# A change to a kernel

A Trainium2 kernel in raw Bass. Each change is traced through the code before it is run; then its result is given, and at the end why.

## The inputs

From the reference program:

~~~python
D_MODEL = 1024
BATCH = 1
SEQ = 1024
DEPTH = 1
DEC_BATCH = 8
DEC_SEQ = 16
PAST_LEN = 1024
CHUNK = 64
D_MIX = D_MODEL
D_ATTN = D_MIX // 2
D_POOL = D_MIX - D_ATTN
HEAD_DIM = 64
N_Q_HEADS = D_ATTN // HEAD_DIM
N_KV_HEADS = 2
Q_PER_KV = N_Q_HEADS // N_KV_HEADS
D_KV = N_KV_HEADS * HEAD_DIM
WINDOW = 128
WIN_CHUNKS = WINDOW // CHUNK
ROPE_THETA = 10000.0
POOL_WINDOWS = (2, 4, 8, 16)
N_POOL_GROUPS = len(POOL_WINDOWS)
POOL_GROUP = D_POOL // N_POOL_GROUPS
POOL_HIST = max(POOL_WINDOWS) - 1
D_IN = D_ATTN + 2 * D_KV + D_ATTN + D_POOL + D_POOL
LN_EPS = 1e-5
DN_ALPHA = (2 * DEPTH) ** 0.25
DN_BETA = (8 * DEPTH) ** -0.25
NEG_INF = -1e30
kernel_name = "hybrid_swa_sink_pool_streaming_step"
_drawn_inputs = setup_inputs
def setup_inputs(seed: int = 0) -> dict:
    key = jax.random.key(seed)
    ks = jax.random.split(key, 16)
    f32 = jnp.float32
    rows = min(WINDOW, PAST_LEN)
    nrm = lambda k, s, sc: jax.random.normal(k, s, f32) * sc
    w_in = nrm(ks[7], (DEPTH, D_MODEL, D_IN), D_MODEL ** -0.5)
    v0 = D_ATTN + D_KV
    w_in = w_in.at[:, :, v0:v0 + D_KV].multiply(DN_BETA)
    return {
        "x_prompt": nrm(ks[0], (BATCH, SEQ, D_MODEL), 1.0),
        "x_sample": nrm(ks[1], (DEC_BATCH, DEC_SEQ, D_MODEL), 1.0),
        "cache_k": nrm(ks[2], (DEPTH, DEC_BATCH, rows, N_KV_HEADS, HEAD_DIM), 1.0),
        "cache_v": nrm(ks[3], (DEPTH, DEC_BATCH, rows, N_KV_HEADS, HEAD_DIM), DN_BETA),
        "state_pool": nrm(ks[4], (DEPTH, DEC_BATCH, POOL_HIST, D_POOL), 1.0),
        "c_prompt": nrm(ks[5], (BATCH, D_MODEL), 1.0),
        "c_sample": nrm(ks[6], (DEC_BATCH, D_MODEL), 1.0),
        "w_ada": nrm(ks[8], (DEPTH, D_MODEL, 3 * D_MODEL), 0.5 * D_MODEL ** -0.5),
        "b_ada": nrm(ks[9], (DEPTH, 3 * D_MODEL), 0.02),
        "w_in": w_in,
        "attn_sinks": nrm(ks[10], (DEPTH, N_Q_HEADS), 0.5),
        "w_pool": nrm(ks[11], (DEPTH, N_POOL_GROUPS, POOL_GROUP, POOL_GROUP), POOL_GROUP ** -0.5),
        "pool_scale": 1.0 + nrm(ks[12], (DEPTH, D_POOL), 0.1),
        "w_out": nrm(ks[13], (DEPTH, D_MIX, D_MODEL), DN_BETA * D_MIX ** -0.5),
        "ln_g": 1.0 + nrm(ks[14], (DEPTH, D_MODEL), 0.05),
        "ln_b": nrm(ks[15], (DEPTH, D_MODEL), 0.02),
    }
def setup_inputs(seed=0):
    import zlib
    import numpy as np
    out = dict(_drawn_inputs(seed))
    spreads = {}
    factors = {'state_pool': 5.01, 'attn_sinks': 8.0, 'pool_scale': 8.0, 'ln_b': 2.869}
    for name, (base, spread) in spreads.items():
        noise = np.random.default_rng([zlib.crc32(name.encode()), seed]).standard_normal(out[name].shape)
        drawn = base * np.exp(spread * noise) if base else spread * noise
        out[name] = __import__('jax').numpy.asarray(drawn.astype(out[name].dtype))
    for name, factor in factors.items():
        out[name] = (out[name] * factor).astype(out[name].dtype)
    return out
~~~

## The kernel

This version passes the check below. Parts that the changes do not touch are left out, as marked.

~~~python
import concourse.bass as bass
from concourse import mybir
import numpy as np
F32 = mybir.dt.float32
F32R = mybir.dt.float32r
ALU = mybir.AluOpType
ACT = mybir.ActivationFunctionType
AX = mybir.AxisListType
P = 128
D = 1024
SEQ = 1024
NSEQ = 8
LS = 16
TOK = SEQ + NSEQ * LS
KT = D // P
TILES = TOK // P
NCH = 3
CW = TOK // NCH
PW2 = SEQ - 2 * CW
HD = 64
QB = 64
NQ = 16
WIN = 128
HIST = 15
NSP = NSEQ // 2
NSTEP = NQ + NSP
ALPHA = float(2.0 ** 0.25)
EPS = 1e-5
SCALE = HD ** -0.5
UE = HIST + SEQ
UW = UE + NSEQ * (HIST + LS)
UB = (UW + 7) // 8 * 8
ADA = [0, 2, 1, 3, 4, 5]
K_BLK, V_BLK = 0, 1
GA_BLK = [2, 3, 4, 5]
Q_BLK = [6, 7, 8, 9]
GROUPS = [3, 2, 1, 0]
U_BLK = [10 + 2 * GROUPS.index(g) for g in range(4)]
GP_BLK = [11 + 2 * GROUPS.index(g) for g in range(4)]
NBLK = 18
RAW = 4
XS = 6
KVS = 4
# ... lines 44 to 60 left out
UNITS = unit_list()
NU = len(UNITS)
BLOCK_OF = {"k": [K_BLK], "v": [V_BLK], "ga": GA_BLK, "q": Q_BLK, "u": U_BLK, "gp": GP_BLK}
def block_of(n):
    kind, j, _ = UNITS[n]
    return BLOCK_OF[kind][j] if kind in BLOCK_OF else None
LAST_UNIT = {block_of(n): n for n in range(NU) if block_of(n) is not None}
FIRST_UNIT = {block_of(n): n for n in reversed(range(NU)) if block_of(n) is not None}
LAST_PROJ = max(LAST_UNIT.values())
FREED_BY_ACT = ("v", "u", "r")
def freed_count(n):
    act = UNITS[n][0] in FREED_BY_ACT
    return act, sum((UNITS[m][0] in FREED_BY_ACT) == act for m in range(n + 1))
def count(kinds, n):
    return sum(UNITS[m][0] in kinds for m in range(n + 1))
def unit_index(kind, j, c):
    return UNITS.index((kind, j, c))
GATES = [n for n in range(NU) if UNITS[n][0] in ("ga", "gp")]
PLACES = [n for n in range(28, LAST_PROJ) if block_of(n) is not None] + [NU + m for m in range(2 * TILES)]
SLOTS = {PLACES[(5 * s) // 4]: [s] for s in range(NSTEP + 2)}
def keys_of(i):
    if i >= NQ:
        return WIN, LS
    nk = min(i + 1, 3) * QB
    return min(nk, WIN), max(nk - WIN, 0)
def seconds(i):
    return sum(keys_of(s)[1] > 0 for s in range(i + 1))
def hybrid_step(nc, x_all, cT_d, bT_d, w_ada, w_in, w_out, w_pool, pscale_d, sinkp_d, sinks_d, kcT, vc, kc_tail, vc_tail,
                histT, ln_g, ln_b, ident_d, sel_d, ebc_d, brow_d, cos_d, sin_d,
                y_out, kT_out, vT_out, upT_out, usT_out, kcT_out, vc_out):
    top = [nc.sbuf_base + 31 & ~31]
    def place(name, shape, dt=F32, at=None):
        size = 4
        for s in shape[1:]:
            size *= s
        if at is None:
            at = top[0]
            top[0] = (at + size + 31) & ~31
        return nc.alloc_sbuf_tensor_at(name, shape, dt, offset=at)
    def region(size):
        at = top[0]
        top[0] = (at + size + 31) & ~31
        return at
    r_h = region(2 * KT * TOK * 4)
    h_hi = place("h_hi", [P, KT, TOK], F32R, at=r_h)
    h_lo = place("h_lo", [P, KT, TOK], F32R, at=r_h + KT * TOK * 4)
# ... lines 107 to 109 left out
    xnT = place("xnT", [P, KT, TOK], at=r_mx)
# ... lines 111 to 116 left out
    wada = [place(f"wada{i}", [P, KT, 512], at=r_h + o * TOK * 4) for i, o in enumerate((0, KT, KT // 2, KT + KT // 2))]
# ... lines 118 to 184 left out
    rden = place("rden", [P, 2, 4])
    invc = place("invc", [P, HIST])
    fix = place("fix", [P, HIST])
    proj_ps = nc.alloc_psum_tensor("proj_ps", [P, 3, 512], F32)
    s_ps = nc.alloc_psum_tensor("s_ps", [P, 2, 512], F32)
    t_ps = nc.alloc_psum_tensor("t_ps", [P, 2, 512], F32)
    o_ps = nc.alloc_psum_tensor("o_ps", [P, 512], F32)
    sem = nc.alloc_semaphore
    ld_c = sem("ld_c"); ld_id = sem("ld_id"); ld_small = sem("ld_small"); ld_cs = sem("ld_cs"); ld_brow = sem("ld_brow")
    ld_ada = [sem(f"ld_ada{i}") for i in range(4)]
    ld_late = sem("ld_late")
    ld_x = [sem(f"ld_x{i}") for i in range(XS)]
    ld_w = [sem(f"ld_w{i}") for i in range(RAW)]
    ld_kv = [sem(f"ld_kv{i}") for i in range(KVS)]
    ld_hist = sem("ld_hist"); ld_ln = sem("ld_ln")
    ld_xf = [sem(f"ld_xf{i}") for i in range(2)]
    st_y = [sem(f"st_y{i}") for i in range(2)]
    st_u = sem("st_u"); st_misc = sem("st_misc"); st_k = sem("st_k"); st_v = sem("st_v")
    ada_done = sem("ada_done"); sel_done = sem("sel_done"); xt_done = sem("xt_done"); unit_done = sem("unit_done")
    vt_done = sem("vt_done"); s_done = sem("s_done"); t_done = sem("t_done"); pv_done = sem("pv_done"); y_done = sem("y_done")
    thc_done = sem("thc_done"); xn_done = sem("xn_done"); ada_evac = sem("ada_evac"); xte_a = sem("xte_a")
    hhi_done = sem("hhi_done"); whi_done = sem("whi_done"); act_free = sem("act_free"); th_done = sem("th_done")
    exp_done = sem("exp_done"); es_done = sem("es_done"); pt1_done = sem("pt1_done"); mhi_done = sem("mhi_done"); yn_done = sem("yn_done")
    dve_step = sem("dve_step"); c_done = sem("c_done"); stats_done = sem("stats_done"); xte_v = sem("xte_v"); mod_done = sem("mod_done")
    hx_done = sem("hx_done"); hlo_v = sem("hlo_v"); dve_free = sem("dve_free"); rope_done = sem("rope_done"); mg_done = sem("mg_done")
    d_done = sem("d_done"); max_done = sem("max_done"); p_done = sem("p_done"); pt2_done = sem("pt2_done"); mix_done = sem("mix_done")
    vte_done = sem("vte_done"); mlo_v = sem("mlo_v"); mlo_p = sem("mlo_p"); r_done = sem("r_done"); g_done = sem("g_done"); wlo_v = sem("wlo_v"); consts_v = sem("consts_v")
    pool_step = sem("pool_step"); rstd_done = sem("rstd_done"); wlo_done = sem("wlo_done"); hlo_p = sem("hlo_p"); sum_done = sem("sum_done")
    yb_done = sem("yb_done")
    def cols(c):
        return slice(CW * c, CW * (c + 1))
    block = nc.Block()
    with block as block:
        @block.sync
        def _(sp):
            sp.dma_start(cT[:], cT_d).then_inc(ld_c, 16)
            def load_ada(a):
                sp.dma_start(wada[a][:], w_ada[ADA[a]]).then_inc(ld_ada[a], 16)
            def load_x(t):
                if t >= XS:
                    sp.wait_ge(xt_done, 2 * (t - XS + 1))
                sp.dma_start(xs[:, t % XS, :], x_all[t]).then_inc(ld_x[t % XS], 16)
            def load_w(b):
                if b >= RAW:
                    sp.wait_ge(whi_done, b - RAW + 1)
                    sp.wait_ge(wlo_done, b - RAW + 1)
                sp.dma_start(w_raw[:, b % RAW], w_in[b]).then_inc(ld_w[b % RAW], 16)
            def load_w_out(k):
                b = NBLK + k
                sp.wait_ge(whi_done, b - RAW + 1)
                if k < RAW:
                    sp.wait_ge(wlo_done, b - RAW + 1)
                elif k % 2 == 0:
                    sp.wait_ge(wlo_v, (k - RAW) // 2 + 1)
                else:
                    sp.wait_ge(wlo_done, NBLK + (k - RAW) // 2 + 1)
                sp.dma_start(wo_raw[:, b % RAW], w_out[k]).then_inc(ld_w[b % RAW], 16)
            def load_kv(p):
                pair = slice(2 * p, 2 * p + 2)
                sp.dma_start(Ks[:, p], kcT[pair].rearrange("s p t -> p s t")).then_inc(ld_kv[p], 16)
                sp.dma_start(Vs[:, p], vc[pair].rearrange("s p d -> p s d")).then_inc(ld_kv[p], 16)
            def samples_u():
                return uext[:, UE:UW].rearrange("p (s t) -> p s t", t=HIST + LS)
            def load_history(s):
                if s == 0:
                    sp.wait_ge(rope_done, 15)
                else:
                    sp.wait_ge(d_done, s)
                    sp.wait_ge(st_u, 32 * s)
                sp.dma_start(samples_u()[:, :, 0:HIST], histT[GROUPS[s]]).then_inc(ld_hist, 16)
            def store_u(s):
                g = GROUPS[s]
                sp.wait_ge(act_free, freed_count(unit_index("u", g, NCH - 1))[1])
                sp.dma_start(upT_out[g], uext[:, UE - HIST:UE]).then_inc(st_u, 16)
                sp.dma_start(usT_out[g], samples_u()[:, :, LS:HIST + LS]).then_inc(st_u, 16)
            load_ada(0)
            load_x(0)
            sp.dma_start(ident[:], ident_d).then_inc(ld_id, 16)
            sp.dma_start(sel[:], sel_d).then_inc(ld_id, 16)
            sp.dma_start(bT[:], bT_d).then_inc(ld_id, 16)
            load_x(1)
            load_x(2)
            load_ada(1)
            load_w(0)
            load_w(1)
            load_ada(2)
            load_ada(3)
            load_x(3)
            load_x(4)
            load_x(5)
            sp.dma_start(cosT[:], cos_d).then_inc(ld_cs, 16)
            sp.dma_start(sinT[:], sin_d).then_inc(ld_cs, 16)
            load_x(6)
            load_x(7)
            load_x(8)
            load_w(2)
            sp.dma_start(ebc[:], ebc_d).then_inc(ld_small, 16)
            sp.dma_start(wp[:], w_pool).then_inc(ld_small, 16)
            sp.dma_start(psc[:], pscale_d).then_inc(ld_small, 16)
            sp.dma_start(skp[:], sinkp_d).then_inc(ld_small, 16)
            sp.dma_start(sks[:], sinks_d).then_inc(ld_small, 16)
            load_w(3)
            sp.wait_ge(xt_done, 2 * TILES)
            sp.dma_start(wada_late[:], w_ada[ADA[4]]).then_inc(ld_late, 16)
            load_w(4)
            sp.wait_ge(ada_done, 5)
            sp.dma_start(wada_late[:], w_ada[ADA[5]]).then_inc(ld_late, 16)
            load_w(5)
            sp.wait_ge(ada_evac, 6)
# ... lines 294 to 342 left out
            for half in range(2):
                w = slice(512 * half, 512 * (half + 1))
                sp.wait_ge(yb_done, TILES + half)
                sp.dma_start(y_out[last][:, w], yr[:, last % 2, w]).then_inc(st_y[last % 2], 16)
            sp.wait_ge(st_y[0], 16 * (TILES // 2 + 2))
            sp.wait_ge(st_y[1], 16 * (TILES // 2))
            sp.wait_ge(st_k, 16)
            sp.wait_ge(st_v, 16)
            sp.wait_ge(st_u, 32 * 4)
            sp.wait_ge(st_misc, 16 * 2)
        @block.tensor
        def _(pe):
            def ada(a):
                if a < 4:
                    w = wada[a]
                    pe.wait_ge(ld_ada[a], 16)
                else:
                    w = wada_late
                    pe.wait_ge(ld_late, 16 * (a - 3))
                if a == 0:
                    pe.wait_ge(c_done, 1)
                if a >= 2:
                    pe.wait_ge(ada_evac, a - 1)
                for k in range(KT):
                    g = 32 * (k % 4)
                    mm = pe.matmul(s_ps[g:g + 32, a % 2, :], cpad[:, k, :], w[:, k, :], start=(k < 4), stop=(k >= 4), tile_position=(0, g))
                mm.then_inc(ada_done, 1)
            def select(a):
                pe.wait_ge(ada_evac, a + 1)
                if a:
                    pe.wait_ge(mod_done, a)
                for m in range(4):
                    mm = pe.matmul(o_ps[:, 9 * m:9 * m + 9], part[:, a % 2, P * m:P * (m + 1)], sel[:], start=True, stop=True)
                mm.then_inc(sel_done, 1)
            def x_transpose(t):
                pe.wait_ge(xn_done, t + 1)
                if t == 0:
                    pe.wait_ge(ld_id, 48)
                for h in range(2):
                    if t:
                        pe.wait_ge(xte_a if h else xte_v, t)
                    for k in range(4):
                        mm = pe.transpose(t_ps[:, h, P * k:P * (k + 1)], xs[:, t % XS, P * (4 * h + k):P * (4 * h + k + 1)], ident[:])
                    mm.then_inc(xt_done, 1)
            def wait_bank(n):
                if n >= 3:
                    act, v = freed_count(n - 3)
                    pe.wait_ge(act_free if act else dve_free, v)
            def unit(n, slices=range(KT)):
                kind, j, c = UNITS[n]
                bank = proj_ps[:, n % 3, :]
                if slices[0] == 0:
                    wait_bank(n)
                if kind == "z":
                    pe.wait_ge(d_done, GROUPS.index(j) + 1)
                    pe.wait_ge(ld_small, 80)
                    dd = sB if j % 2 == 0 else sA
                    mm = pe.matmul(bank[:, 0:CW], wp[:, j, :], dd[:, cols(c)], start=True, stop=True)
                elif kind == "r":
                    pe.wait_ge(ld_brow, 16)
                    mm = pe.matmul(bank[:], ebc[:, j, :], part[:, c, :], start=True, stop=True)
                else:
                    b = block_of(n)
                    w = b % 2
                    if n == FIRST_UNIT[b] and slices[0] == 0:
                        pe.wait_ge(whi_done, b + 1)
                        pe.wait_ge(wlo_done, b + 1)
                    if kind == "k":
                        for k in slices:
                            if k % 2 == 0:
                                pe.wait_ge(hhi_done, 4 * c + k // 2 + 1)
                            pe.matmul(bank[:, 0:CW], w_hi[:, w, k, :], h_hi[:, k, cols(c)], start=(k == 0), stop=False)
                            pe.matmul(bank[:, 0:CW], w_lo[:, w, k, :], h_hi[:, k, cols(c)], start=False, stop=False)
                        for k in slices:
                            if k % 2 == 0:
                                g = 4 * c + k // 2
                                pe.wait_ge(hlo_p if g % 2 else hlo_v, g // 2 + 1)
                            mm = pe.matmul(bank[:, 0:CW], w_hi[:, w, k, :], h_lo[:, k, cols(c)], start=False, stop=(k == KT - 1))
                    else:
                        for k in slices:
                            hi, lo = h_hi[:, k, cols(c)], h_lo[:, k, cols(c)]
                            pe.matmul(bank[:, 0:CW], w_hi[:, w, k, :], hi, start=(k == 0), stop=False)
                            pe.matmul(bank[:, 0:CW], w_hi[:, w, k, :], lo, start=False, stop=False)
                            mm = pe.matmul(bank[:, 0:CW], w_lo[:, w, k, :], hi, start=False, stop=(k == KT - 1))
                if slices[-1] == KT - 1:
                    mm.then_inc(unit_done, 1)
# ... lines 429 to 504 left out
            def slot(i):
                if 0 <= i - 2 < NSTEP:
                    values(i - 2)
                if 0 <= i - 1 < NSTEP:
                    p_transposes(i - 1)
                if i < NSTEP:
                    scores(i)
            def output_half(t, halves, k):
                for half in halves:
                    o = proj_ps[:, (NU + 2 * t + half) % 3, :]
                    w = slice(512 * half, 512 * (half + 1))
                    pe.matmul(o, m_hi[:, t % 2, k, :], wo_hi[:, k, w], start=(k == 0), stop=False)
                    pe.matmul(o, m_hi[:, t % 2, k, :], wo_lo[:, k, w], start=False, stop=False)
                    mm = pe.matmul(o, m_lo[:, t % 2, k, :], wo_hi[:, k, w], start=False, stop=(k == KT - 1))
                    if k == KT - 1:
                        mm.then_inc(y_done, 1)
            low, high = range(KT // 2), range(KT // 2, KT)
            ada(0)
            x_transpose(0)
            x_transpose(1)
            x_transpose(2)
            ada(1)
            select(0)
            select(1)
            unit(0, low)
            unit(1, low)
            ada(2)
            select(2)
            ada(3)
            select(3)
            x_transpose(3)
            unit(0, high)
            x_transpose(4)
            unit(1, high)
            x_transpose(5)
            after = {2: [(x_transpose, 6), (x_transpose, 7), (x_transpose, 8)],
                     6: [(v_transposes, 0), (v_transposes, 1)], 7: [(ada, 4), (v_transposes, 2), (v_transposes, 3)],
                     8: [(v_transposes, 4), (v_transposes, 5)], 11: [(ada, 5)]}
            for n in range(2, NU):
                unit(n)
                for f, a in after.get(n, []):
                    f(a)
                for i in SLOTS.get(n, []):
                    slot(i)
            for t in range(TILES):
                pe.wait_ge(mhi_done, t + 1)
                if t == 0:
                    pe.wait_ge(mlo_v, 1)
                    wait_bank(NU)
                    wait_bank(NU + 1)
                    for k in range(KT):
                        pe.wait_ge(whi_done, NBLK + k + 1)
                        pe.wait_ge(wlo_v if k % 2 == 0 else wlo_done, (0 if k % 2 == 0 else NBLK) + k // 2 + 1)
                        output_half(0, (0, 1), k)
                    for i in SLOTS.get(NU, []) + SLOTS.get(NU + 1, []):
                        slot(i)
                    continue
                pe.wait_ge(mlo_p, t)
                for half in range(2):
                    m = 2 * t + half
                    if m < 3:
                        wait_bank(NU + m)
                    else:
                        pe.wait_ge(g_done, m - 2)
                    for k in range(KT):
                        output_half(t, (half,), k)
                    for i in SLOTS.get(NU + m, []):
                        slot(i)
        @block.scalar
        def _(act):
            def normalise(t):
                act.wait_ge(rstd_done, t + 1)
                act.activation(xs[:, t % XS, :], xs[:, t % XS, :], ACT.Identity, bias=nmr[:, t:t + 1], scale=rstd[:, t:t + 1]).then_inc(xn_done, 1)
            def evac_ada(a):
                act.wait_ge(ada_done, a + 1)
                if a >= 2:
                    act.wait_ge(sel_done, min(a - 1, 4))
                act.activation(part[:, a % 2, :], s_ps[:, a % 2, :], ACT.Identity, scale=0.5).then_inc(ada_evac, 1)
            def evac_xt(t):
                act.wait_ge(xt_done, 2 * t + 2)
                act.activation(xnT[:, 4:8, P * t:P * (t + 1)], t_ps[:, 1, :].rearrange("p (k t) -> p k t", t=P), ACT.Copy).then_inc(xte_a, 1)
            def h_high(c, groups=range(4)):
                for g in groups:
                    act.wait_ge(hx_done, 4 * c + g + 1)
                    act.activation(h_hi[:, 2 * g:2 * g + 2, cols(c)], xnT[:, 2 * g:2 * g + 2, cols(c)], ACT.Copy).then_inc(hhi_done, 1)
            def w_high(b):
                act.wait_ge(ld_w[b % RAW], 16 * (b // RAW + 1))
                if b >= 2:
                    act.wait_ge(unit_done, LAST_UNIT[b - 2] + 1)
                act.activation(w_hi[:, b % 2], w_raw[:, b % RAW], ACT.Copy).then_inc(whi_done, 1)
            def evac_unit(n):
                kind, j, c = UNITS[n]
                src = proj_ps[:, n % 3, 0:CW]
                if kind in ("k", "q", "z"):
                    return
                act.wait_ge(unit_done, n + 1)
                if kind == "v":
                    act.activation(vT[:, cols(c)], src, ACT.Copy).then_inc(act_free, 1)
                elif kind in ("ga", "gp"):
                    i = GATES.index(n)
                    if i >= 2:
                        act.wait_ge(dve_free, freed_count(GATES[i - 2])[1])
                    act.activation(th[:, i % 2, :], src, ACT.Tanh, scale=0.5).then_inc(th_done, 1)
                elif kind == "u":
                    if c == 0:
                        s = GROUPS.index(j)
                        if s == 0:
                            act.wait_ge(rope_done, 15)
                        else:
                            act.wait_ge(d_done, s)
                            act.wait_ge(st_u, 32 * s)
                    if c < 2:
                        act.activation(uext[:, HIST + CW * c:HIST + CW * (c + 1)], src, ACT.Copy).then_inc(act_free, 1)
                    else:
                        act.activation(uext[:, HIST + 2 * CW:UE], src[:, 0:PW2], ACT.Copy)
                        act.activation(uext[:, UE:UW].rearrange("p (s t) -> p s t", t=HIST + LS)[:, :, HIST:],
                                       src[:, PW2:CW].rearrange("p (s t) -> p s t", t=LS), ACT.Copy).then_inc(act_free, 1)
                else:
                    if j == 0 and c == 0:
                        act.wait_ge(d_done, 4)
                        act.wait_ge(st_u, 32 * 4)
                    act.activation(gateB[:, j, 512 * c:512 * (c + 1)], proj_ps[:, n % 3, :], ACT.Copy).then_inc(act_free, 1)
# ... lines 627 to 648 left out
            def wo_high(k):
                i = NBLK + k
                act.wait_ge(ld_w[i % RAW], 16 * (i // RAW + 1))
                act.activation(wo_hi[:, k, :], wo_raw[:, i % RAW, :], ACT.Copy).then_inc(whi_done, 1)
            def mixed_high(t):
                act.wait_ge(mix_done, 2 * t + 2 if t < TILES - 1 else NSTEP)
                act.wait_ge(dve_free, freed_count(unit_index("z", GROUPS[3], t // 3))[1])
                if t >= 2:
                    act.wait_ge(y_done, 2 * (t - 1))
                act.activation(m_hi[:, t % 2], mixed[:, :, P * t:P * (t + 1)], ACT.Copy).then_inc(mhi_done, 1)
            act.wait_ge(ld_c, 16)
            act.activation(thc[:], cT[:], ACT.Tanh, scale=0.5).then_inc(thc_done, 1)
            normalise(0)
            evac_ada(0)
            normalise(1)
            evac_xt(0)
            normalise(2)
            evac_xt(1)
            evac_xt(2)
            evac_ada(1)
            w_high(0)
            h_high(0, (0, 1))
            w_high(1)
            evac_ada(2)
            evac_ada(3)
            normalise(3)
            h_high(0, (2, 3))
            evac_xt(3)
            normalise(4)
            normalise(5)
            evac_xt(4)
            evac_xt(5)
            h_high(1)
            evac_unit(1)
            normalise(6)
            normalise(7)
            evac_xt(6)
            normalise(8)
            evac_xt(7)
            evac_xt(8)
            evac_unit(3)
            h_high(2)
            w_high(2)
            evac_unit(5)
            w_high(3)
            after = {7: 4, 11: 5}
            for n in range(6, NU):
                b = block_of(n)
                evac_unit(n)
                if n in after:
                    evac_ada(after[n])
                for i in SLOTS.get(n, []):
                    slot(i)
                if b is not None and LAST_UNIT[b] == n and b + 2 < NBLK:
                    w_high(b + 2)
            act.wait_ge(unit_done, LAST_PROJ + 1)
            wo_high(0)
# ... lines 706 to 715 left out
        def _(dve):
            steps = [0]
            def link(ins):
                steps[0] += 1
                ins.then_inc(dve_step, 1)
                dve.wait_ge(dve_step, steps[0])
            def stats(t, src):
                b = t % 2
                dve.bn_stats(bnst[:, b, 0:6], src[:, 0:512])
                link(dve.bn_stats(bnst[:, b, 6:12], src[:, 512:1024]))
                mean_var(t)
            def mean_var(t):
                b = t % 2
                link(dve.bn_aggr(mv[:, b, :], bnst[:, b, :]))
                dve.tensor_scalar(nmu[:, t:t + 1], mv[:, b, 0:1], -1.0, None, ALU.mult)
                dve.tensor_scalar(veps[:, t:t + 1], mv[:, b, 1:2], EPS, None, ALU.add).then_inc(stats_done, 1)
            def x_stats(t):
                dve.wait_ge(ld_x[t % XS], 16 * (t // XS + 1))
                stats(t, xs[:, t % XS, :])
            def evac_xt(t):
                dve.wait_ge(xt_done, 2 * t + 1)
                dve.tensor_copy(xnT[:, 0:4, P * t:P * (t + 1)], t_ps[:, 0, :].rearrange("p (k t) -> p k t", t=P)).then_inc(xte_v, 1)
            def modulation(a):
                dve.wait_ge(sel_done, a + 1)
                if a == 0:
                    dve.wait_ge(ld_id, 48)
                ci = ADA[a]
                dst = shT if ci < 2 else s1T
                k0 = 4 * (ci % 2)
                dve.scalar_tensor_tensor(dst[:, k0:k0 + 4, :], o_ps[:, 0:36].rearrange("p (k s) -> p k s", s=9), 0.0 if ci < 2 else 1.0,
                                         bT[:, 4 * ci:4 * ci + 4].unsqueeze(2).to_broadcast([P, 4, 9]), ALU.add, ALU.add).then_inc(mod_done, 1)
            def h_chunk(c, groups=range(4)):
                dve.wait_ge(mod_done, groups[-1] + 1 if c == 0 else 4)
                dve.wait_ge(xte_a, 3 * c + 3)
                dve.wait_ge(xte_v, 3 * c + 3)
                pw = CW if c < 2 else PW2
                if c == 2:
                    v = xnT[:, :, SEQ:TOK].rearrange("p k (s t) -> p k s t", t=LS)
                    for src, op in ((s1T, ALU.mult), (shT, ALU.add)):
                        link(dve.tensor_tensor(v, v, src[:, :, 1:9].unsqueeze(3).to_broadcast([P, KT, NSEQ, LS]), op))
                for g in groups:
                    for k in (2 * g, 2 * g + 1):
                        x = xnT[:, k, CW * c:CW * c + pw]
                        last = dve.tensor_scalar(x, x, s1T[:, k, 0:1], shT[:, k, 0:1], ALU.mult, ALU.add)
                    last.then_inc(hx_done, 1)
                for g in groups:
                    if g % 2 == 0:
                        dve.wait_ge(hhi_done, 4 * c + g + 1)
                        w = slice(2 * g, 2 * g + 2)
                        dve.tensor_tensor(h_lo[:, w, cols(c)], xnT[:, w, cols(c)], h_hi[:, w, cols(c)].bitcast(F32), ALU.subtract).then_inc(hlo_v, 1)
            def evac_unit(n):
                kind, j, c = UNITS[n]
                src = proj_ps[:, n % 3, 0:CW]
                if kind in ("v", "u", "r"):
                    return
                if kind in ("k", "q"):
                    i = count(("k", "q"), n) - 1
                    if i == 0:
                        dve.wait_ge(ld_cs, 32)
                    if kind == "q" and j == 0 and c == 0:
                        dve.wait_ge(ada_done, 6)
                    dve.wait_ge(unit_done, n + 1)
                    r = i % 2
                    dve.stream_shuffle(rt1[:, r, :], src, [(m + 16) % 32 for m in range(32)])
                    dve.tensor_tensor(rt2[:, r, :], src, cosT[:, cols(c)], ALU.mult).then_inc(dve_free, 1)
                    dve.wait_ge(dve_free, freed_count(n)[1])
                    link(dve.tensor_tensor(rt1[:, r, :], rt1[:, r, :], sinT[:, cols(c)], ALU.mult))
                    if kind == "k":
                        dve.tensor_tensor(kT[:, cols(c)], rt1[:, r, :], rt2[:, r, :], ALU.add).then_inc(rope_done, 1)
                        return
                    pw = CW if c < 2 else PW2
                    nq = CW // QB
                    a, b = (x[:, r, 0:pw].rearrange("p (q t) -> p q t", t=QB) for x in (rt1, rt2))
                    last = dve.tensor_tensor(qP[:, nq * c:nq * c + pw // QB, j, :], a, b, ALU.add)
                    if c == 2:
                        a, b = (x[:, r, pw:CW].rearrange("p (s t) -> p s t", t=LS) for x in (rt1, rt2))
                        last = dve.tensor_tensor(qS[:, :, j, :], a, b, ALU.add)
                    last.then_inc(rope_done, 1)
                elif kind in ("ga", "gp"):
                    i = count(("ga", "gp"), n) - 1
                    dve.wait_ge(th_done, i + 1)
                    if n == FIRST_UNIT[GA_BLK[0]]:
                        dve.wait_ge(hlo_p, 6)
                        dve.wait_ge(hhi_done, 12)
                    dst = mixed[:, j if kind == "ga" else 4 + j, cols(c)]
                    dve.scalar_tensor_tensor(dst, th[:, i % 2, :], 1.0, src, ALU.add, ALU.mult).then_inc(dve_free, 1)
                else:
                    dve.wait_ge(unit_done, n + 1)
                    dve.wait_ge(dve_free, freed_count(unit_index("gp", j, c))[1])
                    dst = mixed[:, 4 + j, cols(c)]
                    dve.scalar_tensor_tensor(dst, src, psc2[:, j:j + 1], dst, ALU.mult, ALU.mult).then_inc(dve_free, 1)
            def pool_mean(g):
                w = 2 << g
                s, d = (sA, sB) if g % 2 == 0 else (sB, sA)
                dve.wait_ge(sum_done, GROUPS.index(g) + 1)
                link(dve.tensor_tensor(fix[:, 0:w - 1], s[:, HIST:HIST + w - 1], invc[:, 0:w - 1], ALU.mult))
                dve.scalar_tensor_tensor(d[:, w - 1:SEQ], s[:, HIST + w - 1:UE], 1.0 / w, uext[:, HIST + w - 1:UE], ALU.mult, ALU.subtract)
                dve.tensor_tensor(d[:, 0:w - 1], fix[:, 0:w - 1], uext[:, HIST:HIST + w - 1], ALU.subtract)
                def samples(x):
                    return x[:, UE:UW].rearrange("p (s t) -> p s t", t=HIST + LS)[:, :, HIST:]
                dve.scalar_tensor_tensor(d[:, SEQ:TOK].rearrange("p (s t) -> p s t", t=LS), samples(s), 1.0 / w, samples(uext),
                                         ALU.mult, ALU.subtract).then_inc(d_done, 1)
            def evac_v(m):
                dve.wait_ge(vt_done, m + 1)
                if m < 4:
                    if m < 3:
                        dve.tensor_copy(Vc[:, 4 * m:4 * m + 4, :], t_ps[:, m % 2, :].rearrange("p (c d) -> p c d", d=P)).then_inc(vte_done, 1)
                    else:
                        dve.tensor_copy(Vc[:, 12:15, :], t_ps[:, 1, 0:3 * P].rearrange("p (c d) -> p c d", d=P))
                        dve.tensor_copy(Vc[0:QB, 15, :], t_ps[0:QB, 1, 3 * P:4 * P]).then_inc(vte_done, 1)
                else:
                    dve.tensor_copy(vnew[:, 4 * (m - 4):4 * (m - 3), :], t_ps[0:LS, m % 2, :].rearrange("p (c d) -> p c d", d=P)).then_inc(vte_done, 1)
            def mix(i):
                dve.wait_ge(pv_done, i + 1)
                if i < NQ:
                    g = mixed[:, 0:4, QB * i:QB * (i + 1)]
                    dve.scalar_tensor_tensor(g, o_ps[:, 0:256].rearrange("p (j t) -> p j t", t=QB), 0.5, g, ALU.mult, ALU.mult).then_inc(mix_done, 1)
                else:
                    for e in range(2):
                        t0 = SEQ + LS * (2 * (i - NQ) + e)
                        g = mixed[:, 0:4, t0:t0 + LS]
                        last = dve.scalar_tensor_tensor(g, o_ps[:, HD * e:HD * (e + 1)].rearrange("p (j t) -> p j t", t=LS), 0.5, g, ALU.mult, ALU.mult)
                    last.then_inc(mix_done, 1)
            def slot(i):
# ... lines 840 to 848 left out
                if i < NSTEP:
# ... lines 850 to 859 left out
                    link(dve.scalar_tensor_tensor(negm[:, b, 0:nj], mxs[:, b, 0:nj], -SCALE, sink[:, 0:nj], ALU.mult, ALU.min))
                    dve.tensor_tensor(sdl[:, b, 0:nj], negm[:, b, 0:nj], sink[:, 0:nj], ALU.subtract).then_inc(max_done, 1)
                    dve.wait_ge(exp_done, i + 1)
                    dve.wait_ge(es_done, i + 1)
# ... lines 864 to 871 left out
            for m in range(HIST):
                last = dve.memset(invc[:, m:m + 1], 1.0 / (m + 1))
            link(last)
            x_stats(0)
            x_stats(1)
            evac_xt(0)
            x_stats(2)
            evac_xt(1)
            evac_xt(2)
            modulation(0)
            modulation(1)
            h_chunk(0, (0, 1))
            modulation(2)
            modulation(3)
            x_stats(3)
            h_chunk(0, (2, 3))
            x_stats(4)
            x_stats(5)
            evac_xt(3)
            evac_xt(4)
            evac_xt(5)
            h_chunk(1)
            evac_unit(0)
            x_stats(6)
            x_stats(7)
            x_stats(8)
            evac_xt(6)
            evac_xt(7)
            evac_xt(8)
            evac_unit(2)
            h_chunk(2)
            evac_unit(4)
            after = {6: [0, 1], 7: [2, 3], 8: [4, 5]}
            for n in range(6, NU):
                if n == 9:
                    dve.wait_ge(ld_small, 16 * 5)
                    dve.tensor_scalar(psc2[:], psc[:], 0.5, None, ALU.mult)
                    dve.tensor_scalar(nsp[:], skp[:], -1.0, None, ALU.mult)
                    link(dve.tensor_scalar(nss[:], sks[:], -1.0, None, ALU.mult))
                kind, j, c = UNITS[n]
                evac_unit(n)
                if kind == "gp" and c == (NCH - 1 if j != GROUPS[3] else 0):
                    pool_mean(j)
                for m in after.get(n, []):
                    evac_v(m)
                for i in SLOTS.get(n, []):
                    slot(i)
            def wo_low(k):
                dve.wait_ge(whi_done, NBLK + k + 1)
                dve.tensor_tensor(wo_lo[:, k, :], wo_raw[:, (NBLK + k) % RAW, :], wo_hi[:, k, :].bitcast(F32), ALU.subtract).then_inc(wlo_v, 1)
            wo_low(0)
            dve.wait_ge(mhi_done, 1)
            dve.tensor_tensor(m_lo[:, 0], mixed[:, :, 0:P], m_hi[:, 0].bitcast(F32), ALU.subtract).then_inc(mlo_v, 1)
            for k in range(2, KT, 2):
                wo_low(k)
            for t in range(TILES):
                row = 0 if t < TILES - 1 else 1
                for half in range(2):
# ... lines 930 to 937 left out
                    if t >= 2 and half == 0:
                        dve.wait_ge(st_y[t % 2], 16 * (t // 2))
                    dve.tensor_tensor(r, proj_ps[:, (NU + m) % 3, :], gateB[:, row, w], ALU.mult).then_inc(g_done, 1)
                    dve.wait_ge(g_done, m + 1)
                    dve.wait_ge(ld_xf[t % 2], 16 * (t // 2 + 1))
# ... lines 943 to 945 left out
                    if half:
# ... lines 947 to 954 left out
                        for w in [slice(0, D)] if t < TILES - 1 else [slice(0, 512), slice(512, D)]:
                            dve.scalar_tensor_tensor(r[:, w], r[:, w], rstd[:, TILES + t:TILES + t + 1], lnB[:, w], ALU.mult, ALU.add).then_inc(yb_done, 1)
                    for i in SLOTS.get(NU + m, []):
                        slot(i)
        @block.gpsimd
        def _(pool):
            steps = [0]
            def link(ins):
                steps[0] += 1
                ins.then_inc(pool_step, 1)
                pool.wait_ge(pool_step, steps[0])
            def inv_std(t):
                pool.wait_ge(stats_done, t + 1)
                power = pool.tensor_tensor(rstd[:, t:t + 1], veps[:, t:t + 1], mhalf[:], ALU.pow)
                if t < TILES:
                    link(power)
                    power = pool.tensor_tensor(nmr[:, t:t + 1], nmu[:, t:t + 1], rstd[:, t:t + 1], ALU.mult)
                power.then_inc(rstd_done, 1)
            def w_low(b):
                pool.wait_ge(whi_done, b + 1)
                pool.tensor_tensor(w_lo[:, b % 2], w_raw[:, b % RAW], w_hi[:, b % 2].bitcast(F32), ALU.subtract).then_inc(wlo_done, 1)
            def h_low(c, groups=(1, 3)):
                for g in groups:
                    pool.wait_ge(hhi_done, 4 * c + g + 1)
                    w = slice(2 * g, 2 * g + 2)
                    pool.tensor_tensor(h_lo[:, w, cols(c)], xnT[:, w, cols(c)], h_hi[:, w, cols(c)].bitcast(F32), ALU.subtract).then_inc(hlo_p, 1)
            def window_sums(s, part):
                g = GROUPS[s]
                if s == 0 and part == 0:
                    pool.wait_ge(rope_done, 15)
                    link(pool.memset(uext[:, 0:HIST], 0.0))
                pool.wait_ge(act_free, freed_count(unit_index("u", g, 1 + part))[1])
                if part:
                    pool.wait_ge(ld_hist, 16 * (s + 1))
                elif s:
                    pool.wait_ge(unit_done, unit_index("z", GROUPS[s - 1], NCH - 1) + 1)
                src, lag = uext, 1
                for m in range(g + 1):
                    dst = sA if m % 2 == 0 else sB
                    end = HIST + 2 * CW - (lag - 1)
                    a, b = (end, UW) if part else (2 * lag - 1, end)
                    ins = pool.tensor_tensor(dst[:, a:b], src[:, a:b], src[:, a - lag:b - lag], ALU.add)
                    if m < g or not part:
                        link(ins)
                    src, lag = dst, 2 * lag
                if part:
                    ins.then_inc(sum_done, 1)
            pool.wait_ge(consts_v, 1)
            inv_std(0)
            inv_std(1)
            inv_std(2)
            w_low(0)
            h_low(0, (1,))
            w_low(1)
            inv_std(3)
            h_low(0, (3,))
            inv_std(4)
            inv_std(5)
            h_low(1)
            inv_std(6)
            inv_std(7)
            inv_std(8)
            h_low(2)
            for b in range(2, NBLK):
                s = (b - 12) // 2 if b < NBLK - 1 else 3
                if b >= 12 and (b % 2 == 0):
                    window_sums(s, 0)
                w_low(b)
                if b >= 12 and (b % 2 == 0):
                    window_sums(s, 1)
            window_sums(3, 0)
            window_sums(3, 1)
            for k in range(1, KT, 2):
                pool.wait_ge(whi_done, NBLK + k + 1)
                pool.tensor_tensor(wo_lo[:, k, :], wo_raw[:, (NBLK + k) % RAW, :], wo_hi[:, k, :].bitcast(F32), ALU.subtract).then_inc(wlo_done, 1)
            for t in range(TILES):
                if t + 1 < TILES:
                    pool.wait_ge(mhi_done, t + 2)
                    pool.tensor_tensor(m_lo[:, (t + 1) % 2], mixed[:, :, P * (t + 1):P * (t + 2)], m_hi[:, (t + 1) % 2].bitcast(F32),
                                       ALU.subtract).then_inc(mlo_p, 1)
                inv_std(TILES + t)
def head_dims():
    return np.concatenate([np.r_[16 * q:16 * q + 16, 32 + 16 * q:32 + 16 * q + 16] for q in range(2)])
def projection_columns():
    perm = head_dims()
    pair = [np.r_[HD * j:HD * (j + 1), HD * (4 + j):HD * (5 + j)] for j in range(4)]
    qpair = [np.r_[HD * j + perm, HD * (4 + j) + perm] for j in range(4)]
    k = 512 + np.r_[perm, HD + perm]
    v = 640 + np.arange(P)
    ga = [768 + p for p in pair]
    pooled = [a for g in GROUPS for a in (1280 + P * g + np.arange(P), 1792 + P * g + np.arange(P))]
    return np.concatenate([k, v, *ga, *qpair, *pooled])
def tables():
    pos = np.concatenate([np.arange(SEQ), np.tile(1024 + np.arange(LS), NSEQ)]).astype(np.float32)
# ... lines 1049 to 1066 left out
def kernel(x_prompt, x_sample, cache_k, cache_v, state_pool, c_prompt, c_sample, w_ada, b_ada, w_in, attn_sinks, w_pool,
# ... lines 1068 to 1070 left out
    A = np.asarray
# ... lines 1072 to 1077 left out
    pair = np.concatenate([np.r_[HD * j:HD * (j + 1), HD * (4 + j):HD * (5 + j)] for j in range(4)])
    arrays = {
# ... lines 1080 to 1088 left out
        "sinks_d": np.tile(np.repeat(sinks.reshape(2, 4).T, LS, axis=0), (2, 1)),
# ... lines 1090 to 1106 left out
    args = {n: nc.dram_tensor(n, a.shape, mybir.dt.from_np(a.dtype), kind="ExternalInput").ap() for n, a in arrays.items()}
    args.update({n: nc.dram_tensor(n, s, F32, kind="ExternalOutput").ap() for n, s in outs.items()})
# ... lines 1109 to 1114 left out
    def sample_cache(old, new):
        return np.concatenate([old.reshape(NSEQ, WIN - LS, 2, HD), new[WIN:].reshape(NSEQ, LS, 2, HD)], 1)[None]
# ... lines 1117 to 1121 left out
~~~

## The check

Each version is built for the chip and then run in the instruction-level simulator with its race detector on. The run must end, and the outputs must be finite and agree with the reference within bounds. A version can fail by a data race, a semaphore race, a deadlock, NaN or inf, wrong values, a read of memory that it has not written, or a refusal by the build. The simulator fills memory that was never written with NaN and refuses most reads of bytes that still belong to an earlier tile. The race detector takes semaphore waits and drains, with what follows from them, as order. Queue order serves between TensorE's matmuls and transposes, except in the row-tile case below; on another engine it does not order a compute instruction's write after an earlier compute instruction's read, whatever the distance. It also counts as data races, when nothing orders them, two engines on one PSUM bank and 32-partition quadrant, reads included; two matmuls from different row tiles of one tiling mode into one bank and quadrant; and two Pool instructions in which different Q7 cores both read or both write the same 16 partitions, the cores being counted from each operand's start partition. A wait on an engine's compute instruction covers its earlier compute instructions. Most reads of SBUF or PSUM bytes last written under another tensor's name are refused, padding included.

## Change 1, to the kernel above

~~~diff
--- before.py
+++ after.py
@@ -78,6 +78,7 @@
 GATES = [n for n in range(NU) if UNITS[n][0] in ("ga", "gp")]
 PLACES = [n for n in range(28, LAST_PROJ) if block_of(n) is not None] + [NU + m for m in range(2 * TILES)]
 SLOTS = {PLACES[(5 * s) // 4]: [s] for s in range(NSTEP + 2)}
+H_ORDER = [(c, g) for pair in ((0, 1), (2, 3)) for c in range(2) for g in pair] + [(2, g) for g in range(4)]
 def keys_of(i):
     if i >= NQ:
         return WIN, LS
@@ -191,7 +192,7 @@
     o_ps = nc.alloc_psum_tensor("o_ps", [P, 512], F32)
     sem = nc.alloc_semaphore
     ld_c = sem("ld_c"); ld_id = sem("ld_id"); ld_small = sem("ld_small"); ld_cs = sem("ld_cs"); ld_brow = sem("ld_brow")
-    ld_ada = [sem(f"ld_ada{i}") for i in range(4)]
+    ld_ada = [[sem(f"ld_ada{i}_{h}") for h in range(2)] for i in range(4)]
     ld_late = sem("ld_late")
     ld_x = [sem(f"ld_x{i}") for i in range(XS)]
     ld_w = [sem(f"ld_w{i}") for i in range(RAW)]
@@ -219,7 +220,9 @@
         def _(sp):
             sp.dma_start(cT[:], cT_d).then_inc(ld_c, 16)
             def load_ada(a):
-                sp.dma_start(wada[a][:], w_ada[ADA[a]]).then_inc(ld_ada[a], 16)
+                for h in range(2):
+                    k = slice(KT // 2 * h, KT // 2 * (h + 1))
+                    sp.dma_start(wada[a][:, k, :], w_ada[ADA[a]][:, k, :]).then_inc(ld_ada[a][h], 16)
             def load_x(t):
                 if t >= XS:
                     sp.wait_ge(xt_done, 2 * (t - XS + 1))
@@ -267,15 +270,15 @@
             load_ada(1)
             load_w(0)
             load_w(1)
-            load_ada(2)
-            load_ada(3)
             load_x(3)
             load_x(4)
             load_x(5)
+            load_ada(2)
+            load_ada(3)
+            load_x(6)
+            load_x(7)
             sp.dma_start(cosT[:], cos_d).then_inc(ld_cs, 16)
             sp.dma_start(sinT[:], sin_d).then_inc(ld_cs, 16)
-            load_x(6)
-            load_x(7)
             load_x(8)
             load_w(2)
             sp.dma_start(ebc[:], ebc_d).then_inc(ld_small, 16)
@@ -355,7 +358,6 @@
             def ada(a):
                 if a < 4:
                     w = wada[a]
-                    pe.wait_ge(ld_ada[a], 16)
                 else:
                     w = wada_late
                     pe.wait_ge(ld_late, 16 * (a - 3))
@@ -364,6 +366,8 @@
                 if a >= 2:
                     pe.wait_ge(ada_evac, a - 1)
                 for k in range(KT):
+                    if a < 4 and k % (KT // 2) == 0:
+                        pe.wait_ge(ld_ada[a][k // (KT // 2)], 16)
                     g = 32 * (k % 4)
                     mm = pe.matmul(s_ps[g:g + 32, a % 2, :], cpad[:, k, :], w[:, k, :], start=(k < 4), stop=(k >= 4), tile_position=(0, g))
                 mm.then_inc(ada_done, 1)
@@ -410,13 +414,13 @@
                     if kind == "k":
                         for k in slices:
                             if k % 2 == 0:
-                                pe.wait_ge(hhi_done, 4 * c + k // 2 + 1)
+                                pe.wait_ge(hhi_done, H_ORDER.index((c, k // 2)) + 1)
                             pe.matmul(bank[:, 0:CW], w_hi[:, w, k, :], h_hi[:, k, cols(c)], start=(k == 0), stop=False)
                             pe.matmul(bank[:, 0:CW], w_lo[:, w, k, :], h_hi[:, k, cols(c)], start=False, stop=False)
                         for k in slices:
                             if k % 2 == 0:
-                                g = 4 * c + k // 2
-                                pe.wait_ge(hlo_p if g % 2 else hlo_v, g // 2 + 1)
+                                i = H_ORDER.index((c, k // 2))
+                                pe.wait_ge(hlo_p if i % 2 else hlo_v, i // 2 + 1)
                             mm = pe.matmul(bank[:, 0:CW], w_hi[:, w, k, :], h_lo[:, k, cols(c)], start=False, stop=(k == KT - 1))
                     else:
                         for k in slices:
@@ -526,21 +530,22 @@
             ada(1)
             select(0)
             select(1)
+            x_transpose(3)
             unit(0, low)
+            x_transpose(4)
             unit(1, low)
+            x_transpose(5)
             ada(2)
             select(2)
+            unit(2, low)
             ada(3)
             select(3)
-            x_transpose(3)
-            unit(0, high)
-            x_transpose(4)
-            unit(1, high)
-            x_transpose(5)
-            after = {2: [(x_transpose, 6), (x_transpose, 7), (x_transpose, 8)],
+            for n in range(3):
+                unit(n, high)
+            after = {3: [(x_transpose, 6), (x_transpose, 7), (x_transpose, 8)],
                      6: [(v_transposes, 0), (v_transposes, 1)], 7: [(ada, 4), (v_transposes, 2), (v_transposes, 3)],
                      8: [(v_transposes, 4), (v_transposes, 5)], 11: [(ada, 5)]}
-            for n in range(2, NU):
+            for n in range(3, NU):
                 unit(n)
                 for f, a in after.get(n, []):
                     f(a)
@@ -585,7 +590,7 @@
                 act.activation(xnT[:, 4:8, P * t:P * (t + 1)], t_ps[:, 1, :].rearrange("p (k t) -> p k t", t=P), ACT.Copy).then_inc(xte_a, 1)
             def h_high(c, groups=range(4)):
                 for g in groups:
-                    act.wait_ge(hx_done, 4 * c + g + 1)
+                    act.wait_ge(hx_done, H_ORDER.index((c, g)) + 1)
                     act.activation(h_hi[:, 2 * g:2 * g + 2, cols(c)], xnT[:, 2 * g:2 * g + 2, cols(c)], ACT.Copy).then_inc(hhi_done, 1)
             def w_high(b):
                 act.wait_ge(ld_w[b % RAW], 16 * (b // RAW + 1))
@@ -665,24 +670,25 @@
             normalise(2)
             evac_xt(1)
             evac_xt(2)
+            w_high(0)
+            w_high(1)
             evac_ada(1)
-            w_high(0)
+            normalise(3)
             h_high(0, (0, 1))
-            w_high(1)
-            evac_ada(2)
-            evac_ada(3)
-            normalise(3)
-            h_high(0, (2, 3))
             evac_xt(3)
             normalise(4)
+            evac_xt(4)
             normalise(5)
-            evac_xt(4)
             evac_xt(5)
-            h_high(1)
-            evac_unit(1)
+            evac_ada(2)
+            h_high(1, (0, 1))
+            evac_ada(3)
+            h_high(0, (2, 3))
+            h_high(1, (2, 3))
             normalise(6)
             normalise(7)
             evac_xt(6)
+            evac_unit(1)
             normalise(8)
             evac_xt(7)
             evac_xt(8)
@@ -744,8 +750,8 @@
                 k0 = 4 * (ci % 2)
                 dve.scalar_tensor_tensor(dst[:, k0:k0 + 4, :], o_ps[:, 0:36].rearrange("p (k s) -> p k s", s=9), 0.0 if ci < 2 else 1.0,
                                          bT[:, 4 * ci:4 * ci + 4].unsqueeze(2).to_broadcast([P, 4, 9]), ALU.add, ALU.add).then_inc(mod_done, 1)
-            def h_chunk(c, groups=range(4)):
-                dve.wait_ge(mod_done, groups[-1] + 1 if c == 0 else 4)
+            def h_ops(c, groups=range(4)):
+                dve.wait_ge(mod_done, groups[-1] + 1)
                 dve.wait_ge(xte_a, 3 * c + 3)
                 dve.wait_ge(xte_v, 3 * c + 3)
                 pw = CW if c < 2 else PW2
@@ -758,11 +764,11 @@
                         x = xnT[:, k, CW * c:CW * c + pw]
                         last = dve.tensor_scalar(x, x, s1T[:, k, 0:1], shT[:, k, 0:1], ALU.mult, ALU.add)
                     last.then_inc(hx_done, 1)
+            def h_low(c, groups):
                 for g in groups:
-                    if g % 2 == 0:
-                        dve.wait_ge(hhi_done, 4 * c + g + 1)
-                        w = slice(2 * g, 2 * g + 2)
-                        dve.tensor_tensor(h_lo[:, w, cols(c)], xnT[:, w, cols(c)], h_hi[:, w, cols(c)].bitcast(F32), ALU.subtract).then_inc(hlo_v, 1)
+                    dve.wait_ge(hhi_done, H_ORDER.index((c, g)) + 1)
+                    w = slice(2 * g, 2 * g + 2)
+                    dve.tensor_tensor(h_lo[:, w, cols(c)], xnT[:, w, cols(c)], h_hi[:, w, cols(c)].bitcast(F32), ALU.subtract).then_inc(hlo_v, 1)
             def evac_unit(n):
                 kind, j, c = UNITS[n]
                 src = proj_ps[:, n % 3, 0:CW]
@@ -878,28 +884,34 @@
             x_stats(2)
             evac_xt(1)
             evac_xt(2)
+            x_stats(3)
             modulation(0)
             modulation(1)
-            h_chunk(0, (0, 1))
+            h_ops(0, (0, 1))
+            x_stats(4)
+            h_low(0, (0,))
+            evac_xt(3)
+            x_stats(5)
+            evac_xt(4)
+            evac_xt(5)
+            h_ops(1, (0, 1))
+            h_low(1, (0,))
             modulation(2)
             modulation(3)
-            x_stats(3)
-            h_chunk(0, (2, 3))
-            x_stats(4)
-            x_stats(5)
-            evac_xt(3)
-            evac_xt(4)
-            evac_xt(5)
-            h_chunk(1)
+            h_ops(0, (2, 3))
+            h_ops(1, (2, 3))
+            h_low(0, (2,))
+            x_stats(6)
+            h_low(1, (2,))
+            x_stats(7)
+            evac_xt(6)
             evac_unit(0)
-            x_stats(6)
-            x_stats(7)
             x_stats(8)
-            evac_xt(6)
             evac_xt(7)
+            evac_unit(2)
             evac_xt(8)
-            evac_unit(2)
-            h_chunk(2)
+            h_ops(2)
+            h_low(2, (0, 2))
             evac_unit(4)
             after = {6: [0, 1], 7: [2, 3], 8: [4, 5]}
             for n in range(6, NU):
@@ -975,7 +987,7 @@
                 pool.tensor_tensor(w_lo[:, b % 2], w_raw[:, b % RAW], w_hi[:, b % 2].bitcast(F32), ALU.subtract).then_inc(wlo_done, 1)
             def h_low(c, groups=(1, 3)):
                 for g in groups:
-                    pool.wait_ge(hhi_done, 4 * c + g + 1)
+                    pool.wait_ge(hhi_done, H_ORDER.index((c, g)) + 1)
                     w = slice(2 * g, 2 * g + 2)
                     pool.tensor_tensor(h_lo[:, w, cols(c)], xnT[:, w, cols(c)], h_hi[:, w, cols(c)].bitcast(F32), ALU.subtract).then_inc(hlo_p, 1)
             def window_sums(s, part):
@@ -1004,14 +1016,15 @@
             inv_std(1)
             inv_std(2)
             w_low(0)
+            inv_std(3)
+            w_low(1)
             h_low(0, (1,))
-            w_low(1)
-            inv_std(3)
-            h_low(0, (3,))
             inv_std(4)
             inv_std(5)
-            h_low(1)
+            h_low(1, (1,))
+            h_low(0, (3,))
             inv_std(6)
+            h_low(1, (3,))
             inv_std(7)
             inv_std(8)
             h_low(2)
~~~

### Trace

1. The diff, in order.
- `H_ORDER`: new list of (c, g) pairs for the h groups.
- `ld_ada`: a pair of semaphores per block instead of one. `load_ada` issues two half DMAs into `wada[a]`.
- Sync: `load_x(3..5)` now precede `load_ada(2)`, `load_ada(3)`; `load_x(6)`, `load_x(7)` precede cos/sin.
- PE `ada`: waits at k = 0 and k = 4. `unit` kind k: waits on `hhi_done`, `hlo_v`, `hlo_p` by `H_ORDER` index.
- PE order: `x_transpose(3..5)` earlier, `unit(2, low)` added, three high halves, `after` key 2 becomes 3, loop from 3.
- ACT: `h_high` wait by `H_ORDER`; start order rewritten, with `evac_unit(1)` after `evac_xt(6)`.
- DVE: `h_chunk` split into `h_ops` and `h_low`; start order rewritten, `evac_xt(6)` before `evac_unit(0)`.
- Pool: `h_low` wait by `H_ORDER`; start order rewritten.

2. Half loads. `k = slice(KT // 2 * h, KT // 2 * (h + 1))` gives 0:4 and 4:8. The matmul loop waits `ld_ada[a][0]` at k = 0 and `ld_ada[a][1]` at k = 4, 16 each. Each semaphore has one DMA, so 16 means landed, which agrees with the DMA page of the Trainium skill: only the full 16 shows that all data arrived. Four more semaphores stay under the 256 on the core, of which some are reserved.

3. Order counters. `H_ORDER` is (0,0),(0,1),(1,0),(1,1),(0,2),(0,3),(1,2),(1,3),(2,0)..(2,3).
- `hx_done` on DVE: `h_ops(0,(0,1))`, `h_ops(1,(0,1))`, `h_ops(0,(2,3))`, `h_ops(1,(2,3))`, `h_ops(2)`: the same order.
- `hhi_done` on ACT: the same order.
- `hlo_v`: (0,0),(1,0),(0,2),(1,2),(2,0),(2,2) are indices 0,2,4,6,8,10, so `i // 2 + 1` is 1 to 6.
- `hlo_p`: (0,1),(1,1),(0,3),(1,3),(2,1),(2,3) are indices 1,3,5,7,9,11, again 1 to 6.
The counts agree.

4. Is a wada block overwritten by h while PE still reads it? One row of `h_hi` is 4608 bytes. wada0 is at 0 to 16384 (h_hi k 0..3), wada2 at 18432 (h_hi k 4..7), wada1 and wada3 likewise in h_lo. `h_high(0, (0, 1))` waits `hx_done`, after `mod_done` 2, after `sel_done` 2, after `ada_evac` 2, after `ada_done` 2. Groups 2 and 3 follow `mod_done` 4, hence `ada_done` 4. Writes by group stay in their own k rows, so nothing overlaps a live weight.

5. Does `mod_done >= groups[-1] + 1` suffice? For (0,1) it is 2: blocks ADA 0 and 2 fill shT and s1T for k 0..3. For (2,3) it is 4: ADA 1 and 3 fill k 4..7. `h_ops(2)` takes `range(4)[-1] + 1` = 4. Enough.

6. Early trips across engines.
- PE: `ada(0)`, transposes 0, 1, 2, `ada(1)`, selects 0 and 1. DVE reaches `x_stats(3)` needing only `load_x(3)`, which has no wait. ACT does `w_high(0)`, `w_high(1)`, `evac_ada(1)`. Pool `inv_std(3)` has `stats_done` 4. `normalise(3)` runs, so `x_transpose(3)` runs with `xte_v`, `xte_a` at 3.
- `unit(0, low)`: `hhi_done` 2, `hlo_v` 1 (after `x_stats(4)`), `hlo_p` 1 (after `w_low(1)`). All arrive.
- `x_transpose(4)`: `xn_done` 5 from `normalise(4)`, `xte_v` 4 from `evac_xt(3)`. `unit(1, low)`: `whi_done` and `wlo_done` 2. `x_transpose(5)`: `xn_done` 6 from `normalise(5)`, after ACT `evac_xt(4)`. All arrive.
- `ada(2)` needs `ada_evac` 1; `select(2)` needs `ada_evac` 3 and `mod_done` 2. `unit(2, low)`: `hhi_done` 4, `hlo_v` 2, `hlo_p` 2. `ada(3)`, `select(3)` follow.
- High halves: `hhi_done` 5 to 8, `hlo_v` 3 and 4, `hlo_p` 3 and 4. Pool's `inv_std(6)` before `h_low(1, (3,))` needs `stats_done` 7 from DVE `x_stats(6)`, which needs `load_x(6)`, which waits `xt_done` 2. All arrive, so `unit_done` reaches 3.

7. Next on PE: the loop `for n in range(3, NU)` starts with `unit(3)`, whose `wait_bank(3)` takes `freed_count(0)`. Which semaphore does that give? `unit_list` is left out, but ACT's printed start evacuates 1, 3, 5 and DVE's 0, 2, 4; ACT never calls `evac_unit(0)`. With the matching call on DVE, unit 0 is freed by DVE; it is not `ga` or `gp`, which would need a `th_done` from ACT, and is likely the k block. So PE waits `dve_free >= 1`, and the first increment of `dve_free` is in `evac_unit(0)`.

8. When does DVE reach `evac_unit(0)`? The new order is `h_low(1, (2,))`, `x_stats(7)`, `evac_xt(6)`, `evac_unit(0)`. `evac_xt(6)` starts with `dve.wait_ge(xt_done, 2 * t + 1)`, which is 13. The transposes 0 to 5 give 12. The thirteenth comes from `x_transpose(6)`, called from `after = {3: [(x_transpose, 6), ...`, that is, after `unit(n)` with n = 3.

9. So is this a cycle? PE in `unit(3)` waits for `dve_free` 1; DVE in `evac_xt(6)` waits for `xt_done` 13; each increment stands behind the other wait in program order. `wait_ge` holds the queue, and neither increment has another source: no other engine raises `dve_free` or `xt_done`. Before the change, `x_transpose(6)` followed `unit(2)`, for which `n >= 3` is false and no bank wait applies, and `evac_unit(0)` came ahead of `evac_xt(6)`. Both moves together close the loop. No timing gets round it.

10. The remaining engines. ACT stops at `evac_xt(6)` on `xt_done` 14, before `evac_unit(1)`. Pool stops at `inv_std(8)`, because `x_stats(8)` is behind DVE's stall. Sync's `load_x(7)` and `load_x(8)` need `xt_done` 4 and 6 and get through, but nothing there feeds either wait.

11. Could a race come before the stall? `bnst` and `mv` reuse: the link on each `bn_aggr` covers its read of `bnst`, and the link on `bn_stats` before each `bn_aggr` covers the reads of `mv` two tiles earlier. DVE `h_low` reads xnT after `hhi_done`, which follows `hx_done`. The s_ps banks are rewritten after `ada_evac`, t_ps after `xte_a` and `xte_v`, o_ps after `mod_done`. `unit(2, low)` opens an accumulation in a third bank, separate from units 0 and 1. None found.

12. Forecast: the renumbering and the half loads look sound, but the run should stop with PE at `wait_bank(3)` and DVE at `evac_xt(6)`, each holding back the increment that the other needs. This is certain on every schedule, so a deadlock is expected as the first failure.

Verdict before the run: it deadlocks (chance of passing: 3 in 100).

### Result

The version deadlocked.

~~~text
DeadlockException: Deadlock detected!
simulate(): machine quiescent with 63 timeline(s) still parked — deadlock:
  core 0 I-163: parked on SemWait { wait: SyncWait { sync_type: semaphore, id: 140, ant_name: Some("xt_done"), wait_mode: sem_ge_imm, wait_value: Some(18), wait_reg: None }, receive_overhead_ns: 0 }
  core 0 I-3032: parked on SemWait { wait: SyncWait { sync_type: semaphore, id: 140, ant_name: Some("xt_done"), wait_mode: sem_ge_imm, wait_value: Some(14), wait_reg: None }, receive_overhead_ns: 8 }
  core 0 I-3626: parked on SemWait { wait: SyncWait { sync_type: semaphore, id: 140, ant_name: Some("xt_done"), wait_mode: sem_ge_imm, wait_value: Some(13), wait_reg: None }, receive_overhead_ns: 7 }
[cut]
~~~

## Trying a fix

Steps 7 to 9 of the trace found this. The message's `xt_done` 13 at I-3626 is DVE's `evac_xt(6)`, 14 at I-3032 is ACT's `evac_xt(6)`, and 18 at I-163 is Sync's wait for `2 * TILES`. The repair must free bank 0 before DVE waits for 13.

~~~diff
--- before.py
+++ after.py
@@ -905,6 +905,6 @@
             h_low(1, (2,))
             x_stats(7)
+            evac_unit(0)
             evac_xt(6)
-            evac_unit(0)
             x_stats(8)
             evac_xt(7)
~~~

`evac_unit(0)` needs `unit_done` 1 and `ld_cs` 32, and neither depends on `x_transpose(6)`. It raises `dve_free` to 1, so `unit(3)` runs and the transposes follow. ACT then passes `evac_xt(6)` and frees unit 1 before `unit(4)`; DVE frees unit 2 before `unit(5)`. The counts by `H_ORDER` stay as they are. The remaining risk is a second fault in the reordered start or in lines left out, which looks small. Chance of passing: 90 in 100.

The patched version passed the check.

The pass confirms that the cycle was the fault and that no second one lay behind it under this check; the patched version was not run on a chip. The patch cures it by swapping two DVE calls, adding no wait. It gives up the early copy of tile 6 ahead of `evac_unit(0)`, a small part of the change. The try's "must" is too strict: by the code, issuing `x_transpose(6)` before `unit(3)` would also do, with bank 0 freed after DVE's wait for 13; not run.

## Why change 1 failed

The rule that decides the case comes from the code: a wait blocks its queue, so two increments that each stand behind the other's wait never come. Before the change either order alone prevented this: `x_transpose(6)` followed `unit(2)`, which has no bank wait, and `evac_unit(0)` came before `evac_xt(6)`. A chip would hang too, since the Trainium skill's page on debugging hangs names unsatisfiable semaphore waits as a cause.

The trace in hindsight. The forecast was right, and steps 7 to 9 decided it. Step 7 rests on the left-out `unit_list` for the kind of unit 0 and infers it from the printed start lists of ACT and DVE; the pass after the swap agrees. The printed part of the message shows the waits on `xt_done` alone; PE's wait for `dve_free` is read from the code. The patched version keeps the `H_ORDER` counts, the half loads and the early `unit(2, low)`, so the check's silence there supports steps 2 to 6 and 11 under the simulator.

To carry over. When work is reordered on in-order queues, take each moved wait, and each wait whose increment moved, and find the instruction that raises it. Then check that no earlier wait on that producer's queue, a bank wait included, needs something placed behind the wait in question, directly or through other queues.
